# A change to a kernel

A Trainium2 kernel in raw Bass. Each change is traced through the code before it is run; then its result is given, and at the end why.

## The inputs

From the reference program:

~~~python
D_MODEL = 1024
BATCH = 1
SEQ = 512
DEPTH = 1
GRID_W = 64
CTX_LEN = 256
EPS = 1e-6
ROPE_BASE = 10000.0
Q_BLOCK = 128
N_MOD = 6
S5_WIDTH = D_MODEL // 4
S5_GROUP = 16
S5_GROUPS = S5_WIDTH // S5_GROUP
S5_STATE = 64
S5_DT_MIN = 0.001
S5_DT_MAX = 0.1
DIFF_HEADS = 4
DIFF_HEAD_DIM = 64
DIFF_V_DIM = 2 * DIFF_HEAD_DIM
DIFF_QK_WIDTH = DIFF_HEADS * 2 * DIFF_HEAD_DIM
DIFF_WIDTH = DIFF_HEADS * DIFF_V_DIM
DIFF_SCALE = DIFF_HEAD_DIM ** -0.5
MLA_HEADS = 4
MLA_Q_RANK = D_MODEL // 4
MLA_KV_RANK = D_MODEL // 8
MLA_NOPE = 64
MLA_ROPE = 32
MLA_V = 64
MLA_WIDTH = MLA_HEADS * MLA_V
MLA_SCALE = (MLA_NOPE + MLA_ROPE) ** -0.5
MIX_WIDTH = S5_WIDTH + DIFF_WIDTH + MLA_WIDTH
IN_SIZES = (S5_WIDTH, DIFF_QK_WIDTH, DIFF_QK_WIDTH, DIFF_WIDTH, MLA_Q_RANK, MLA_KV_RANK, MLA_ROPE)
IN_WIDTH = sum(IN_SIZES)
MOE_GROUPS = 4
MOE_PER_GROUP = 8
MOE_EXPERTS = MOE_GROUPS * MOE_PER_GROUP
MOE_TOP_K = 2
MOE_HIDDEN = D_MODEL // 2
kernel_name = "hybrid_s5_diffattn_mla_hmoe_dit"
~~~

The reference program's inputs, by name, type and shape:

~~~text
x: float32 [1, 512, 1024]
c: float32 [1, 1024]
ctx: float32 [1, 256, 1024]
c_ctx: float32 [1024]
w_mod: float32 [1, 1024, 6144]
b_mod: float32 [1, 6144]
norm_mix_g: float32 [1, 1024]
norm_ffn_g: float32 [1, 1024]
w_in: float32 [1, 1024, 2208]
s5_a_re: float32 [1, 2, 16, 64]
s5_a_im: float32 [1, 2, 16, 64]
s5_log_step: float32 [1, 2, 16]
s5_b_re: float32 [1, 2, 16, 64, 16]
s5_b_im: float32 [1, 2, 16, 64, 16]
s5_c_re: float32 [1, 2, 16, 16, 64]
s5_c_im: float32 [1, 2, 16, 16, 64]
s5_d: float32 [1, 256]
s5_w_glu: float32 [1, 256, 256]
s5_b_glu: float32 [1, 256]
diff_lambda: float32 [1, 4, 64]
diff_subln_g: float32 [1, 128]
mla_q_norm_g: float32 [1, 256]
mla_w_uq: float32 [1, 256, 384]
mla_kv_norm_g: float32 [1, 128]
mla_w_ukv: float32 [1, 128, 512]
w_out: float32 [1, 1024, 1024]
moe_w_group: float32 [1, 1024, 4]
moe_b_group: float32 [1, 4]
moe_w_router: float32 [1, 1024, 32]
moe_b_router: float32 [1, 32]
moe_w1: float32 [1, 32, 1024, 512]
moe_w3: float32 [1, 32, 1024, 512]
moe_w2: float32 [1, 32, 512, 1024]
final_norm_g: float32 [1024]
~~~

## The kernel

This version passes the check below. Parts that the changes do not touch are left out, as marked.

~~~python
import math
from contextlib import ExitStack
import concourse.bass as bass
from concourse import mybir
F32 = mybir.dt.float32
I32 = mybir.dt.int32
ALU = mybir.AluOpType
ACT = mybir.ActivationFunctionType
AX = mybir.AxisListType
P = 128
D = 1024
KD = D // P
# ... lines 13 to 15 left out
NLT = LAT // P
# ... lines 17 to 35 left out
TOPK = 2
NTRI = LAT * TOPK // 65
# ... lines 38 to 49 left out
    ins = [("in", Z_Q - S5W, S5W), ("in", Z_Q, 512), ("in", Z_K, 512), ("in", Z_M, Z_ALL - Z_M), ("in", Z_V, 512)]
    plan = mod(0) + ins + mod(1) + mod(2) + [("out", 0), ("out", 1)]
    return plan, [0, 1, 2, 0, 1, 2, 0, 1, 2] + [0, 1] * 4 + [2, 0]
def build(nc, a, out):
    ctx = ExitStack()
    sems = {}
    def sem(name):
        if name not in sems:
            sems[name] = ctx.enter_context(nc.semaphore(name))
        return sems[name]
# ... lines 60 to 66 left out
        def settle(self):
            self.eng.wait_ge(self.sem, self.n)
    with ctx:
        def sb(name, shape, dt=F32):
            return ctx.enter_context(nc.sbuf_tensor(name, shape, dt))
# ... lines 72 to 74 left out
        HTR = BIG[:, 12288:18432]
        QKV = sb("QKV", [P, 8192])
# ... lines 77 to 79 left out
        CST = sb("CST", [P, 3 * P])
        ident, ones, tri = CST[:, 0:P], CST[:, P:2 * P], CST[:, 2 * P:3 * P]
# ... lines 82 to 89 left out
        GM = sb("GM", [P, D])
# ... lines 91 to 96 left out
        sml = sb("sml", [P, 512])
# ... lines 98 to 106 left out
        epsb = sb("epsb", [P, 1])
# ... lines 108 to 117 left out
        PS = ctx.enter_context(nc.psum_tensor("PS", [P, 4096], F32))
        def bank(b, n=512, off=0):
            return PS[:, 512 * b + off:512 * b + off + n]
# ... lines 121 to 160 left out
        XN = QKV[:, 0:4096].rearrange("p (t d) -> p t d", t=NLT)
        lane1 = QKV[:, 6144:7168].rearrange("p (k t l) -> p k t l", k=TOPK, t=NLT)
        blk1 = QKV[:, 7168:7168 + 3 * NLT * NBLK].rearrange("p (t c b) -> p t c b", t=NLT, c=3)
        blk_of = [blk1[:, :, 0:2, :], S5Z[:, 11520:11520 + 2 * NLT * NBLK].rearrange("p (t c b) -> p t c b", t=NLT, c=2)]
        picked = lane1[:, 0].rearrange("p t l -> p (t l)")[:, 0:TOPK * NLT * NE].rearrange("p (k t e) -> p k t e", k=TOPK, t=NLT)
        GF = QKV[:, 4096:5120]
        fng = QKV[:, 5120:6144]
        ot1 = QKV[:, 6144:7168]
        hfT = HTR[:, 0:4096].rearrange("p (k t) -> p k t", k=KD)
        xhf = S5R[:, 0:4096].rearrange("p (t d) -> p t d", t=NLT)
        hg = MP[:, 6144:7168]
        hgT = QKV[:, 7168:8192].rearrange("p (k s) -> p k s", k=KD)
        ysb = QKV[:, 6144:7168]
        hid = GM[:, 0:512]
        hidT = GM[:, 512:1024].rearrange("p (k s) -> p k s", k=4)
        sg = wglu[:, :, :].rearrange("p k n -> p (k n)")
        rt = S5Z[:, 8192:11520]
        logit = rt[:, 0:144].rearrange("p (t e) -> p t e", t=NLT)
        rev = rt[:, 912:912 + NE]
        mask = rt[:, 144:272].rearrange("p (t e) -> p t e", t=NLT)
        oneh = rt[:, 272:528].rearrange("p (k t e) -> p k t e", k=TOPK, t=NLT)
        emsk = rt[:, 528:656].rearrange("p (t e) -> p t e", t=NLT)
        ra = rt[:, 656:784].rearrange("p (t e) -> p t e", t=NLT)
        rb = rt[:, 784:912].rearrange("p (t e) -> p t e", t=NLT)
        tri_inc, tri128 = rt[:, 1000:1032], rt[:, 1032:1064]
        fb_b, hb_b = rt[:, 1064:1192], rt[:, 1320:1448]
        fqh, endv, tots = rt[:, 2304:2307], rt[:, 2308:2311], rt[:, 2312:2315]
        nbt, left = rt[:, 1196:1200], rt[:, 1448:1449]
        cmpf, cmpq, cmph = rt[:, 1740:1740 + NBLK], rt[:, 2320:2320 + NBLK], rt[:, 1200:1200 + NBLK]
        triI128, rest128 = rt[:, 1504:1536], rt[:, 1536:1568]
        tdb, opp128, qb_b = rt[:, 2384:2512], rt[:, 2512:2544], rt[:, 2544:2672]
        cum = rt[:, 1640:1736].rearrange("p (t e) -> p t e", t=NLT - 1)
        virt, three, less1, kk, not_q, is_h, not_f, in_mix, in_q, quart, vw, vq = (
            rt[:, (1800 if i < 4 else 2424) + 64 * i:(1800 if i < 4 else 2424) + 64 * i + NBLK] for i in range(12))
        n3q, nq, n3f, end_q, n_fq, n_all, cq, cf = (rt[:, 2060 + i:2061 + i] for i in range(8))
        wexp, last2, lanes = rt[:, 1568:1569], rt[:, 1570:1571], rt[:, 3200:3328]
        goh = rt[:, 1260:1276].rearrange("p (t g) -> p t g", t=NLT)
        gra = rt[:, 1276:1292].rearrange("p (t g) -> p t g", t=NLT)
        gidxf = rt[:, 1292:1308].rearrange("p (t g) -> p t g", t=NLT)
        junk = S5R[:, 8960:9984]
        junk2 = HTR[:, 4096:5120]
        rp = MP[:, 5648:6672].rearrange("p (i n) -> p i n", i=4)
# ... lines 203 to 208 stand in the diff
        u_d = dram("u_d", [2 * P, CH, NCH])
        k_d = dram("k_d", [P, 2, KW])
        y_d = dram("y_d", [2 * P, CH, NCL])
        xh_d = dram("xh_d", [LAT, D])
        pair_d = dram("pair_d", [TOPK * LAT + 1, D])
        perm_d = dram("perm_d", [2, D])
        plan, slot_of = stream_plan()
        NL = len(plan)
        at = {what: n for n, what in enumerate(plan)}
        KH = KD // 2
        wbuf = [x.rearrange("p (m n) -> p m n", m=3) for x in (BIG[:, 0:12288], BIG[:, 12288:24576], S5Z[:, 0:12288])]
        def w13(side):
            return wbuf[side][:, 0:2].rearrange("p m (k h) -> p m k h", k=KD)
        def w2s(side):
            return wbuf[side][:, 2].rearrange("p (k d) -> p k d", k=4)
        def wslot(n, width=512):
            return W[:, slot_of[n], 0:KD * width].rearrange("p (k n) -> p k n", k=KD)
        def mslot(n):
            return W[:, slot_of[n], :].rearrange("p (k n) -> p k n", k=2)
        def before_in_slot(n):
            same = [m for m in range(n) if slot_of[m] == slot_of[n]]
            return same[-1] if same else None
        U_ORDER = (0, 2, 1, 3)
        ztiles = [("u", h) for h in U_ORDER]
        ztiles += [("q", t) for t in range(NCT, NT)] + [("k", t) for t in range(NT)] + [("m", t) for t in range(NT)]
        ztiles += [("v", t) for t in range(5)] + [("uq", 2), ("uq", 3), ("uq", 4), ("g", 0), ("g", 1), ("v", 5), ("uq", 5)]
        ztiles += [("kn", i) for i in range(4)] + [("nv", i) for i in range(3)]
        zi = {w: n for n, w in enumerate(ztiles)}
        turns = [w for w in ztiles if w[0] in ("q", "k", "m")] + [("uq", 2), ("uq", 3), ("kr", 0), ("uq", 4), ("uq", 5)]
        ti = {w: n for n, w in enumerate(turns)}
        blocks = [("d", h, t) for h in range(DH) for t in range(NLT)] + [("l", h, t) for h in range(MH) for t in range(NLT)]
        units = [(b, m) for b, w in enumerate(blocks) for m in range(2 if w[0] == "d" else 1)]
        unit0 = {b: min(u for u, (bb, _) in enumerate(units) if bb == b) for b in range(len(blocks))}
        NHD = DH + MH
        first_u = lambda b: unit0[b]
        last_u = lambda b: unit0[b] + (1 if blocks[b][0] == "d" else 0)
        ND = 2 * DH * NLT
        def unit_row(u):
            at0 = 1024 * (u % 3) if u < ND else 1024 * (u % 2)
            return PS[:, at0:at0 + TOK]
# ... lines 249 to 270 left out
        def _(sp):
            sp.dma_start(rows[R_C:R_C + 8], a["c"][0].rearrange("(r e) -> r e", e=P)).then_inc(sem("c_in"), 16)
            sp.dma_start(rows[R_CC:R_CC + 8], a["c_ctx"].rearrange("(r e) -> r e", e=P)).then_inc(sem("c_in"), 16)
            def load_tokens(t):
                src = a["ctx"][0, t * P:(t + 1) * P, :] if t < NCT else a["x"][0, (t - NCT) * P:(t - NCT + 1) * P, :]
                sp.dma_start(xs[:, t, :], src).then_inc(sem(f"tile_in{t}"), 16)
# ... lines 277 to 294 left out
            for t in range(NLT):
                sp.dma_start(XN[:, t, :], a["x"][0, t * P:(t + 1) * P, :]).then_inc(sem("xr_in"), 16)
            sp.dma_start(GF, a["b_mod"][0][F_G * D:(F_G + 1) * D].partition_broadcast(P)).then_inc(sem("gf_in"), 16)
            sp.wait_ge(sem("b7"), b7_n[("o", DH - 1)] + 1)
            sp.dma_start(fng, a["final_norm_g"].partition_broadcast(P)).then_inc(sem("fng_in"), 16)
# ... lines 300 to 361 left out
            for t in range(NLT):
                for k in range(TOPK):
                    sp.dma_start(yk_of[t][:, k, :], pair_d[k * LAT + t * P:k * LAT + (t + 1) * P, :]).then_inc(
                        sem(f"tile_in{t}"), 16)
            for t in range(NLT):
                sp.wait_ge(sem("fin"), t + 1)
                sp.dma_start(out[0, t * P:(t + 1) * P, :], XN[:, t, :]).then_inc(sem("out_done"), 16)
            sp.wait_ge(sem("out_done"), 16 * NLT)
        @block.gpsimd
        def _(pool):
            st = Chain(pool, "pool_steps")
            st(pool.memset(CST[:, 0:P], 0.0))
            st(pool.memset(ones, 1.0))
            st(pool.memset(epsb[:, :], EPS))
            st(pool.memset(held[:, :], 0.0))
            st.settle()
            pool.affine_select(out=ident, in_=ident, compare_op=ALU.not_equal, fill=1.0, base=0,
                               pattern=[[-1, P]], channel_multiplier=1).then_inc(sem("ident"), 1)
            st(pool.affine_select(out=tri, in_=ones, compare_op=ALU.is_gt, fill=0.0, base=0,
# ... lines 381 to 384 left out
            for half in range(2):
                r = slice(GRID_W * half, GRID_W * half + GRID_W)
# ... lines 387 to 399 left out
            pool.memset(epsb[:, :], EPS).then_inc(sem("consts"), 1)
# ... lines 401 to 412 left out
            small(GM[:, :], a["b_mod"][0][M_G * D:(M_G + 1) * D].partition_broadcast(P), "gm_in")
# ... lines 414 to 479 left out
            def scatter(b):
# ... lines 481 to 485 left out
                pool.indirect_dma_start(pair_d, bass.IndirectOffsetOnAxis(sidx[:, 0:1], 0), ysb, None,
                                        bounds_check=TOPK * LAT, oob_is_err=False).then_inc(sem("y_sc"), 16)
# ... lines 488 to 503 left out
        def _(pe):
            mm, tr = pe.matmul, pe.transpose
            pe.wait_ge(sem("ident"), 1)
            pe.wait_ge(sem("c_in"), 32)
            tr(bank(1, R_BMOD), rows[0:R_BMOD, :], ident[0:R_BMOD, 0:R_BMOD]).then_inc(sem("c_t"), 1)
            def ring_wait(n):
                pe.wait_ge(sem(f"ring_in{slot_of[n]}"), 16 * sum(slot_of[m] == slot_of[n] for m in range(n + 1)))
            def mod_rows(g, r, b):
                n = at[("mod", g, r)]
                ring_wait(n)
                for kk in range(2):
                    k = 2 * r + kk
                    for j in range(4):
                        ins = mm(PS[32 * j:32 * j + 32, 512 * b:512 * b + 512], silu_c[:, k, :],
                                 mslot(n)[:, kk, 512 * j:512 * j + 512], start=(k == 0), stop=(k == KD - 1))
                ins.then_inc(sem("mod_used"), 1)
            def turn_mod(g, b):
                pe.wait_ge(sem("modrow"), g + 1)
                for j in range(4):
                    ins = tr(bank(b, P, j * P), modrow_of[g][:, j * P:(j + 1) * P], ident)
                ins.then_inc(sem("modt"), 1)
            def turn_tokens(t):
# ... lines 526 to 529 left out
                for k in range(KD):
                    ins = tr(bank(2 * (t % 3) + k // 4, P, (k % 4) * P), xs[:, t, k * P:(k + 1) * P], ident)
# ... lines 532 to 535 left out
            tr(bank(0, NROW), rows[0:NROW, :], ident[0:NROW, 0:NROW]).then_inc(sem("cols_t"), 1)
            pe.wait_ge(sem("lsb"), 1)
            tr(bank(7, 16), lsb[:, :, :].rearrange("p g s -> p (g s)"), ident[0:16, 0:16]).then_inc(sem("ls_t"), 1)
# ... lines 539 to 553 left out
            for i in range(8):
                ins = tr(bank(6 + i // 4, P, (i % 4) * P), cn[:, i, :], ident)
# ... lines 556 to 567 left out
            def turn_tile(w):
# ... lines 569 to 574 left out
                if w[0] in ("q", "k"):
                    for h in range(DH):
                        ins = tr(bank(b, P, h * P), src[:, h * P:(h + 1) * P], ident)
                elif w[0] == "m":
                    lat = w[1] >= NCT
                    for j in range(0 if lat else 2, 3):
                        ins = tr(bank(b, P, j * P), src[:, j * P:(j + 1) * P], ident)
                else:
                    for h in range(MH):
                        ins = tr(PS[0:MQ, 512 * b + h * P:512 * b + (h + 1) * P], src[:, h * MQ:(h + 1) * MQ], ident)
                ins.then_inc(sem("turned"), 1)
            def turn_rope():
# ... lines 587 to 589 left out
                for t in range(NT):
                    ins = tr(PS[0:MR, 2048 + t * P:2048 + (t + 1) * P], KR[:, t, :], ident)
# ... lines 592 to 605 left out
            def project(kind, t):
                w = (kind, t)
                dst = z_bank(w)
                tok = slice(t * P, (t + 1) * P)
# ... lines 610 to 617 left out
                else:
                    pe.wait_ge(sem("turned_out"), ti[("m", t)] + 1)
                    lt = slice((t - NCT) * P, (t - NCT + 1) * P)
# ... lines 621 to 623 left out
            def s5_kernel(d):
# ... lines 625 to 630 left out
                for c in range(2):
                    for r in range(2):
                        for j in range(4):
                            q = 4 * c + j
                            ins = mm(PS[32 * j:32 * j + 32, 512 * 6 + c * P:512 * 6 + (c + 1) * P], BBar[:, r, q, :],
# ... lines 636 to 638 left out
            def s5_turn(d):
                pe.wait_ge(sem("pb"), d + 1)
                for c in range(4):
# ... lines 642 to 645 left out
                    for j in range(4):
                        r, q = divmod(4 * c + j, NPAIR)
                        ins = tr(bank(6 + c % 2, P, j * P), PB[:, r, q].rearrange("p i n -> p (i n)"), ident)
                    ins.then_inc(sem("pb_t"), 1)
            def s5_inputs(d, r):
                pe.wait_ge(sem("pbt"), 4 * (d + 1))
                pe.wait_ge(sem("u_in"), 16 * CH)
                for hq in range(2):
# ... lines 654 to 656 left out
                    for j in range(4):
                        q = 4 * hq + j
                        for g2 in range(2):
                            at0 = 512 * (6 + hq) + j * NCH
                            ins = mm(PS[NS * g2:NS * g2 + NS, at0:at0 + NCH],
                                     PBT[:, r, q, NS * g2:NS * g2 + NS], UU[:, 2 * q + g2, :], start=True, stop=True)
                    ins.then_inc(sem("bu"), 1)
            def s5_outputs(d):
# ... lines 665 to 674 left out
                for r in range(2):
                    for q in range(NPAIR):
                        for g2 in range(2):
                            s = slice(NS * g2, NS * g2 + NS)
# ... lines 679 to 772 left out
            def scores(u):
# ... lines 774 to 777 left out
                if kind == "d":
                    s, kt, qt = slice(DHD * m, DHD * m + DHD), KT, QT
                else:
                    s, kt, qt = slice(0, MQ), MKT, MQT
# ... lines 782 to 785 left out
            def turn_probs(b, dst, ks):
                for i, k in enumerate(ks):
                    kind, h, t = blocks[b]
                    src = pbuf[:, 2 * (b % 2) + (1 if kind == "d" else 0), :]
                    ins = tr(PS[:, dst + i * P:dst + (i + 1) * P], src[:, k * P:(k + 1) * P], ident)
# ... lines 791 to 814 left out
            def pair_values(hd, c):
                for k in range(NT):
                    for j in range(2):
                        v0 = MV * (hd - DH - 1 + j)
                        ins = mm(PS[MV * j:MV * j + MV, 3072:3584][:, c], MVV[:, k, v0:v0 + MV], pT[:, j, k, c],
                                 start=(k == 0), stop=(k == NT - 1))
                return ins
            def squares(h):
                bank7(("ss", h))
                pe.wait_ge(sem("sq"), h + 1)
                for t in range(NLT):
                    ins = mm(bank(7, 1, t), sq[:, t * P:(t + 1) * P], ones[:, 0:1], start=True, stop=True)
                ins.then_inc(sem("b7"), 1)
            def roots(h):
                bank7(("root", h))
                pe.wait_ge(sem("diag"), h + 1)
                mm(bank(7), ones, sq, start=True, stop=True).then_inc(sem("b7"), 1)
            def wide(term, half):
                bank7(("wide", term, half))
                q = 32 * (2 * (term % 2) + half)
                mm(bank(7), ones[q:q + 1, :], modrow_of[term // 2][q:q + 1, :], start=True, stop=True).then_inc(sem("b7"), 1)
# ... lines 836 to 858 left out
            for b in range(NBD, len(blocks)):
# ... lines 860 to 867 left out
                if b == 4 * (DH + 2):
                    pe.wait_ge(sem("pt_out"), turned_n(b - 1))
                    pair_values(DH + 1, slice(0, LAT)).then_inc(sem("o_l"), 1)
                if b == len(blocks) - 3:
                    pe.wait_ge(sem("b6_free"), 1)
                if b >= len(blocks) - 3:
                    t = b - len(blocks) + 3
                    pe.wait_ge(sem("pt_out"), turned_n(b - 1))
                    pair_values(NHD - 1, slice(t * P, (t + 1) * P))
                if b == len(blocks) - 1:
                    pe.wait_ge(sem("probs"), len(units) - 1)
                    ring_wait(at[("out", 0)])
                    out_part(0, range(KD - 1))
                turn_whole(b)
            wide(F_G, 0)
            out_part(1, range(KD - 1))
            wide(F_G, 1)
            pe.wait_ge(sem("pt_out"), turned_n(len(blocks) - 1))
            pair_values(NHD - 1, slice(3 * P, 4 * P)).then_inc(sem("o_l"), 1)
            out_part(2, range(KD - 1))
            pe.wait_ge(sem("b6_free"), 2)
            def turn_normed(t):
                pe.wait_ge(sem("xhf"), t + 1)
                if t >= 2:
                    pe.wait_ge(sem("hfT_a"), t - 1)
                    pe.wait_ge(sem("hfT_d"), t - 1)
                for k in range(KD):
                    ins = tr(bank(4 + 2 * (t % 2) + k // 4, P, (k % 4) * P), xhf[:, t, k * P:(k + 1) * P], ident)
                ins.then_inc(sem("xhf_tr"), 1)
            for i in range(3):
                out_part(i, (KD - 1,))
            for i in range(3, 2 * NLT):
                if i >= 4:
                    pe.wait_ge(sem("xn"), i - 3)
                if i == NLT:
                    ring_wait(at[("out", 1)])
                out_part(i, range(KD))
                if i > NLT:
                    turn_normed(i - NLT - 1)
            pe.wait_ge(sem("xn"), 5)
            for t in range(NLT):
                if t == NLT // 2:
                    turn_normed(NLT - 1)
                pe.wait_ge(sem("hfT_a"), t + 1)
                pe.wait_ge(sem("hfT_d"), t + 1)
                for k in range(KD):
# ... lines 914 to 922 stand in the diff
                ins = mm(PS[0:NE, 2560:2561], mask[:, t, :], ones[:, 0:1], start=(t == 0), stop=(t == NLT - 1))
            ins.then_inc(sem("cnt"), 1)
            mm(bank(6, P), tri, mask.rearrange("p t e -> p (t e)"), start=True, stop=False)
            warm(1)
            pe.wait_ge(sem("cum"), 1)
            mm(bank(6, 96, 32), ones, cum.rearrange("p t e -> p (t e)"), start=False, stop=False)
            mm(bank(4, P), ones, tri, start=True, stop=True)
            warm(1)
            pe.wait_ge(sem("nb"), 1)
            ends = PS[0:NE, 2568:2571]
            mm(PS[:, 2564:2567], ones[0:NE, :], fqh[0:NE, :], start=True, stop=True)
            mm(ends, tri_inc[0:NE, :], fqh[0:NE, :], start=True, stop=False)
            mm(ends[:, 1:2], ones[0:NE, 0:NE], fqh[0:NE, 0:1], start=False, stop=False)
            mm(ends[:, 2:3], ones[0:NE, 0:NE], fqh[0:NE, 0:1], start=False, stop=False)
            mm(ends[:, 2:3], ones[0:NE, 0:NE], fqh[0:NE, 1:2], start=False, stop=True).then_inc(sem("ends"), 1)
            mm(bank(6, P).rearrange("p (t e) -> p t e", t=NLT), fb_b[0:NE, :], tri128[0:NE, :].unsqueeze(1).to_broadcast([NE, NLT, NE]),
               start=False, stop=True)
            mm(bank(6, NE, 128), fb_b[0:NE, :], triI128[0:NE, :], start=True, stop=True)
            mm(bank(6, NE, 160), fb_b[0:NE, :], rest128[0:NE, :], start=True, stop=False)
            mm(bank(6, NE, 160), qb_b[0:NE, :], tri128[0:NE, :], start=False, stop=True)
            mm(bank(6, NE, 192), qb_b[0:NE, :], opp128[0:NE, :], start=True, stop=False)
            mm(bank(6, NE, 192), hb_b[0:NE, :], tri128[0:NE, :], start=False, stop=True)
            mm(bank(6, NE, 224), hb_b[0:NE, :], ident[0:NE, 0:NE], start=True, stop=True).then_inc(sem("place"), 1)
            warm(8)
            for k in range(TOPK):
                pe.wait_ge(sem("spread"), k + 1)
                for t in range(NLT):
                    ins = mm(bank(5, 2 * NBLK), lane1[:, k, t, :], blk_of[k][:, t].rearrange("p c b -> p (c b)"),
                             start=(k == 0 and t == 0), stop=(k == TOPK - 1 and t == NLT - 1))
                ins.then_inc(sem("filled"), 1)
            pe.wait_ge(sem("cmp"), 1)
            mm(PS[0:1, 3584:3584 + NBLK], ones[0:NE, 0:1], cmph[0:NE, :], start=True, stop=False)
            mm(PS[0:1, 3584:3584 + NBLK], wexp[0:NE, :], cmpq[0:NE, :], start=False, stop=False)
            mm(PS[0:1, 3584:3584 + NBLK], wexp[0:NE, :], cmpf[0:NE, :], start=False, stop=True).then_inc(sem("bt"), 1)
            warm(3)
            pe.wait_ge(sem("routed"), 1)
# ... lines 959 to 961 left out
            def turn_rows(b):
# ... lines 963 to 966 left out
                for k in range(KD):
                    ins = tr(bank(k // 4, P, (k % 4) * P), hg.rearrange("p (q k) -> p k q", k=KD)[:, k, :], ident)
                ins.then_inc(sem("hg_tr"), 1)
            def up(b, size, side, nth):
# ... lines 971 to 974 left out
                for piece in range(2):
                    pe.wait_ge(sem(f"w13_in{piece}{side}"), 32 * nth)
                    for k in range(KH * piece, KH * (piece + 1)):
                        if size == "quarter":
                            few = hgT[:, k, 64:128].rearrange("p (x b) -> p x b", b=2)[:, :, 0]
                            for n in range(4):
                                w, m = divmod(n, 2)
                                ins = mm(PS[32 * n:32 * n + 32, 1024:1280], few,
                                         w13(side)[:, w, k, 256 * m:256 * m + 256], start=(k == 0), stop=(k == KD - 1))
                            continue
                        for m in range(2):
                            if size == "half":
                                r = slice(64 * m, 64 * m + 64)
                                ins = mm(PS[r, 1024:1536].rearrange("p (m h) -> p m h", m=2), hgT[:, k, 64:128],
# ... lines 989 to 992 left out
            def turn_hid(b, size):
                pe.wait_ge(sem("hid"), b + 1)
                for k in range(4 if size == "full" else 2):
                    m, f = divmod(k, 2)
                    ins = tr(bank(4, P, k * P), hid[:, 256 * m:256 * m + 256].rearrange("p (q f) -> p f q", f=2)[:, f, :], ident)
                ins.then_inc(sem("hid_t"), 1)
            def down(b, size, side, nth):
                pe.wait_ge(sem("hidT"), b + 1)
                pe.wait_ge(sem(f"w2_in{side}"), 16 * nth)
                if not isinstance(b, int) or b >= 1:
                    pe.wait_ge(sem("ysb"), 2 * b)
                if size != "full":
                    for k in range(4):
                        for n in range(2):
                            ins = mm(PS[64 * n:64 * n + 64, 2560:3072], hidT[:, k % 2, 64 * (k // 2):64 * (k // 2) + 64],
                                     w2s(side)[:, k, 512 * n:512 * (n + 1)], start=(k == 0), stop=(k == 3))
                else:
                    for n in range(2):
                        for k in range(4):
                            ins = mm(bank(5 + n), hidT[:, k, :], w2s(side)[:, k, 512 * n:512 * (n + 1)], start=(k == 0), stop=(k == 3))
                ins.then_inc(sem("w2_used"), 1)
            def step(i, j, size, size_before):
                b, side = 3 * i - 2 + j, (1 + j) % 3
                up(b, size, side, i + 1 if j == 2 else i)
                turn_rows(b + 1)
                down(b - 1, size_before, j, i)
                turn_hid(b, size)
            warm(3)
            turn_rows(0)
            warm(2)
            up(0, "half", 0, 1)
            turn_rows(1)
            turn_hid(0, "half")
            with pe.Fori(1, mixed + 1) as i:
                step(i, 0, "half", "half")
                step(i, 1, "full", "half")
                step(i, 2, "quarter", "full")
            with pe.Fori(mixed + 1, small + 1) as i:
                for j in range(3):
                    step(i, j, "quarter", "quarter")
            with pe.Fori(small + 1, last + 1) as i:
# ... lines 1034 to 1039 stand in the diff
            def small(dst, src, name):
                act.dma_start(dst, src).then_inc(sem(name), 16)
            def vec(ap, n):
                return ap.rearrange("(r e) -> r e", e=P)[0:n]
            small(rows[R_BMOD:R_BMOD + 48], vec(a["b_mod"][0], 48), "rows_in")
            act.wait_ge(sem("c_cols"), 1)
            A(silu_t[:, :], cols[:, 0:16], ACT.Sigmoid).then_inc(sem("sig_c"), 1)
            small(rows[R_GMIX:R_GMIX + 8], vec(a["norm_mix_g"][0], 8), "rows_in")
            small(rows[R_GFFN:R_GFFN + 8], vec(a["norm_ffn_g"][0], 8), "rows_in")
            small(rows[R_SD:R_SD + 2], vec(a["s5_d"][0], 2), "rows_in")
            small(rows[R_BGLU:R_BGLU + 2], vec(a["s5_b_glu"][0], 2), "rows_in")
            small(rows[R_QN:R_QN + 2], vec(a["mla_q_norm_g"][0], 2), "rows_in")
            small(rows[R_KVN:R_KVN + 1], vec(a["mla_kv_norm_g"][0], 1), "rows_in")
            small(rows[R_SUB:R_SUB + 1], vec(a["diff_subln_g"][0], 1), "rows_in")
            small(rows[R_ARE:R_ARE + 16], a["s5_a_re"][0].rearrange("d (q g) p -> (d q) (g p)", g=2), "rows_in")
            small(rows[R_AIM:R_AIM + 16], a["s5_a_im"][0].rearrange("d (q g) p -> (d q) (g p)", g=2), "rows_in")
            act.wait_ge(sem("consts"), 1)
            ajk = Chain(act, "act_steps")
            def root_ms(src, n, dst, what, jnk):
                ajk(A(jnk, src, ACT.Square, accum_out=dst))
                ajk.settle()
                A(dst, dst, ACT.Sqrt, scale=1.0 / n, bias=epsb[:, 0:1]).then_inc(sem(what), 1)
            def mod_copy(g, b):
                act.wait_ge(sem("mod_used"), KD // 2 * (g + 1))
                A(modrow_of[g], bank(b), ACT.Copy).then_inc(sem("modrow"), 1)
            def squares_of(t):
                act.wait_ge(sem(f"tile_in{t}"), 16)
                root_ms(xs[:, t, :], D, sml[:, t:t + 1], "x_ms", junk)
            act.wait_ge(sem("turns"), 1)
            A(turn[:, 2], turn[:, 0], ACT.Sin, scale=TWO_PI_DOWN).then_inc(sem("rope_t"), 1)
            A(turn[:, 1], turn[:, 1], ACT.Sin, scale=TWO_PI_DOWN).then_inc(sem("rope_t"), 1)
            act.wait_ge(sem("ls_t"), 1)
            A(s5p[:, 0, :], bank(7, 16), ACT.Exp).then_inc(sem("step"), 1)
            act.wait_ge(sem("lam_s"), 1)
            A(sml[:, 490:492], sml[:, 490:492], ACT.Exp).then_inc(sem("lam_e"), 1)
            act.wait_ge(sem("ars"), 1)
# ... lines 1076 to 1095 left out
            def turn_out(w):
# ... lines 1097 to 1101 left out
                lt = slice((t - NCT) * P, (t - NCT + 1) * P)
                tok = slice(t * P, (t + 1) * P)
# ... lines 1104 to 1109 left out
                elif kind == "kr":
                    act.wait_ge(sem("y_out"), 16 * CH)
                    for h in range(MH):
                        ins = A(MKT[MN:MQ, h, :], PS[0:MR, 2048:2048 + TOK], ACT.Copy)
# ... lines 1114 to 1131 left out
            def squares_of_m(t):
# ... lines 1133 to 1139 left out
                if t >= NCT:
                    A(sml[:, 16 + t:17 + t], sml[:, 16 + t:17 + t], ACT.Sqrt, scale=1.0 / QRANK, bias=epsb[:, 0:1])
                A(sml[:, 24 + t:25 + t], sml[:, 24 + t:25 + t], ACT.Sqrt, scale=1.0 / KVRANK, bias=epsb[:, 0:1]).then_inc(
# ... lines 1143 to 1192 left out
            def probs_out(b, src0, ks, n):
# ... lines 1194 to 1201 left out
                A(pT[:, hd % 2, ks.start:ks.stop, t * P:(t + 1) * P],
                  PS[:, src0:src0 + len(ks) * P].rearrange("p (k q) -> p k q", k=len(ks)), ACT.Copy).then_inc(sem("pt_out"), 1)
# ... lines 1204 to 1238 left out
            for t in range(NLT):
                act.wait_ge(sem("xn"), NLT + t + 1)
                root_ms(XN[:, t, :], D, sml[:, 32 + t:33 + t], "xn_ms", junk2)
# ... lines 1242 to 1251 left out
            A(wts[:, 4, :], wts[:, 4, :], ACT.Exp).then_inc(sem("e_exp"), 1)
# ... lines 1253 to 1264 left out
                    ins = A(hgT[:, k, :], bank(0, P, k * P), ACT.Identity, scale=fcp[:, 0, k:k + 1], bias=fcp[:, 1, k:k + 1])
                ins.then_inc(sem("hgT_a"), 1)
            def silu(b, size):
                act.wait_ge(sem("w13_used"), 2 * b + 2)
                if not isinstance(b, int) or b >= 1:
                    act.wait_ge(sem("hid"), b)
                if size == "quarter":
                    A(sg[64:128, 0:256], PS[0:64, 1024:1280], ACT.Silu).then_inc(sem("sg"), 1)
                else:
                    n = 256 if size == "half" else 512
                    A(sg[:, 0:n], bank(2, n), ACT.Silu).then_inc(sem("sg"), 1)
            def hidden_T(b, size):
                act.wait_ge(sem("hid_t"), b + 1)
                if not isinstance(b, int) or b >= 1:
                    act.wait_ge(sem("w2_used"), b)
                if size == "quarter":
                    for f in range(2):
                        ins = A(hidT[:, f, :].rearrange("p (x b) -> p x b", b=2)[:, :, 0], bank(4, 64, P * f + 64), ACT.Copy)
                    ins.then_inc(sem("hidT"), 1)
                else:
                    n = 2 if size == "half" else 4
                    A(hidT[:, 0:n, :].rearrange("p k s -> p (k s)"), bank(4, n * P), ACT.Copy).then_inc(sem("hidT"), 1)
            def step(b, size):
                silu(b, size)
                rows_T(b + 1)
                hidden_T(b, size)
            act.wait_ge(sem("slots"), 2)
            rows_T(0)
            step(0, "half")
            with act.Fori(1, mixed + 1) as i:
                for j, size in enumerate(("half", "full", "quarter")):
                    step(3 * i - 2 + j, size)
            with act.Fori(mixed + 1, small + 1) as i:
                for j in range(3):
                    step(3 * i - 2 + j, "quarter")
            with act.Fori(small + 1, last + 1) as i:
# ... lines 1301 to 1308 stand in the diff
            st = Chain(dve, "dve_steps")
            tt, ts, stt, cp = V.tensor_tensor, V.tensor_scalar, V.scalar_tensor_tensor, V.tensor_copy
            def bc(ap, n, axis):
                x = ap.unsqueeze(axis)
                shape = list(x.shape)
                shape[axis] = n
                return x.to_broadcast(shape)
            def fraction(x, tmp):
                st(ts(tmp, x, MAGIC, MAGIC, ALU.add, ALU.subtract))
                st.settle()
                st(tt(x, x, tmp, ALU.subtract))
                st.settle()
            st(V.memset(silu_c[:, :, :], 0.0))
            st.settle()
            dve.wait_ge(sem("c_t"), 1)
            cp(cols[:, 0:R_BMOD], bank(1, R_BMOD)).then_inc(sem("c_cols"), 1)
            dve.wait_ge(sem("c_cols"), 1)
            dve.wait_ge(sem("sig_c"), 1)
            tt(silu_c[:, :, 0:2], silu_t[:, :].rearrange("p (v k) -> p k v", v=2),
               cols[:, 0:16].rearrange("p (v k) -> p k v", v=2), ALU.mult).then_inc(sem("silu_c"), 1)
            dve.wait_ge(sem("consts"), 1)
            st(cp(pos_f[:, :, :], pos_i[:, :, :]))
            st(cp(mul_f[:, :, :], mul_i[:, :, :]))
            st(cp(io_f[:, :], io_i))
            st(cp(tok_f[:, :], tok_i))
            st(V.memset(none[:, :], float(SLOT_NONE)))
            st.settle()
            st(V.memset(none[0:1, 0:1], 0.0))
            st(V.memset(none[0:1, 1:2], float(TOPK * LAT + 1)))
            st.settle()
            for axis in range(2):
                for f0, nf, o in ((0, 16, 16 * axis), (16, 8, 32 + 8 * axis)):
                    st(tt(turn[:, 0, :, o:o + nf], bc(pos_f[:, axis, :], nf, 2), bc(freq[:, f0:f0 + nf], NLT, 1), ALU.mult))
            st.settle()
            fraction(turn[:, 0], turn[:, 1])
            st(ts(turn[:, 1], turn[:, 0], 0.25, None, ALU.add))
            st.settle()
            fraction(turn[:, 1], turn[:, 2])
            cp(sml[:, 501:502], epsb[:, :]).then_inc(sem("turns"), 1)
# ... lines 1348 to 1392 left out
            for v in range(2):
                st(stt(gmc[:, :, v], modc[:, 8 * M_SC:8 * M_SC + 8, v], 1.0, cols[:, R_GMIX:R_GMIX + 8],
                       ALU.add, ALU.mult))
            st.settle()
            cp(sml[:, 500:501], epsb[:, :]).then_inc(sem("gmc"), 1)
# ... lines 1398 to 1405 left out
            ctv = PS[:, 3072:4096].rearrange("p (i q g n) -> p i q g n", i=8, q=4, g=2)
            for g2 in range(2):
                s = slice(NS * g2, NS * g2 + NS)
# ... lines 1409 to 1422 left out
            def s5_setup(d, between=lambda i: None):
# ... lines 1424 to 1435 left out
                cp(sml[:, 502:503], epsb[:, :]).then_inc(sem("ang"), 1)
# ... lines 1437 to 1471 left out
                for g2 in range(2):
                    s = slice(NS * g2, NS * g2 + NS)
                    for r in range(2):
                        st(cp(BBar[s, r, :, GRP * g2:GRP * (g2 + 1)], bb[r][s]))
                def times_powers(dst, x0, k0, nk, negate):
# ... lines 1477 to 1488 left out
                    if negate:
                        st(stt(dst[1].rearrange("p q k n -> p (q k n)"), a0.rearrange("p q k n -> p (q k n)"), -1.0,
# ... lines 1491 to 1499 left out
                cp(sml[:, 504:505], epsb[:, :]).then_inc(sem("cl"), 1)
                between(2)
                times_powers([PB[:, 0], PB[:, 1]], bb, k0, CH, False)
                cp(sml[:, 503:504], epsb[:, :]).then_inc(sem("pb"), 1)
# ... lines 1504 to 1508 left out
            def s5_scan(d):
# ... lines 1510 to 1547 left out
                cp(sml[:, 505:506], epsb[:, :]).then_inc(sem("hh"), 1)
# ... lines 1549 to 1572 left out
            def evacuate(w):
# ... lines 1574 to 1617 left out
                if n is not None:
                    cp(sml[:, 506:507], epsb[:, :]).then_inc(sem("qr"), 1)
                cp(sml[:, 507:508], epsb[:, :]).then_inc(sem("z_free"), 1)
# ... lines 1621 to 1644 left out
            for h in range(2):
                st(stt(YT[:, h], UT[:, h, :, NCC:], cols[:, R_SD + h:R_SD + h + 1], YT[:, h], ALU.mult, ALU.add))
# ... lines 1647 to 1660 left out
            cp(sml[:, 511:512], epsb[:, :]).then_inc(sem("qr"), 1)
# ... lines 1662 to 1664 left out
            for mo in range(2):
# ... lines 1666 to 1668 left out
                cp(sml[:, 509 + mo:510 + mo], epsb[:, :]).then_inc(sem("z_free"), 1)
# ... lines 1670 to 1677 left out
            stt(gfc[:, :], modc[:, 8 * F_SC:8 * F_SC + 8, 0], 1.0, cols[:, R_GFFN:R_GFFN + 8], ALU.add,
# ... lines 1679 to 1682 left out
            def combine(b):
# ... lines 1684 to 1698 left out
                stt(p1, p1, sml[:, 209 + u:210 + u], p0, ALU.mult, ALU.add).then_inc(sem("pc"), 1)
            def diagonal(h):
                dve.wait_ge(sem("b7"), b7_n[("root", h - 1) if h >= 1 else ("ss", DH - 1)] + 1)
                tt(sq.rearrange("p (t n) -> p t n", t=NLT), bc(ident, NLT, 1), bc(ssq[:, NLT * h:NLT * h + NLT], P, 2),
                   ALU.mult).then_inc(sem("diag"), 1)
            def sums_of_squares(h):
# ... lines 1705 to 1713 left out
                cp(sml[:, 508:509], epsb[:, :]).then_inc(sem("ssq"), 1)
            def add_wide(term, half):
                dve.wait_ge(sem("b7"), b7_n[("wide", term, half)] + 1)
                dve.wait_ge(sem("gm_in" if term == M_G else "gf_in"), 16)
                g = (GM if term == M_G else GF)[:, 512 * half:512 * half + 512]
# ... lines 1719 to 1722 left out
            for b in range(len(blocks)):
# ... lines 1724 to 1739 left out
                if b in root_at:
                    h = root_at[b]
                    dve.wait_ge(sem("b7"), b7_n[("root", h)] + 1)
                    stt(mix[:, 2 + h, :], mix[:, 2 + h, :], sml[:, 494:495], bank(7), ALU.mult, ALU.mult).then_inc(
# ... lines 1744 to 1750 left out
            def add_mixer(i):
                half, t = divmod(i, NLT)
                c = slice(512 * half, 512 * half + 512)
                dve.wait_ge(sem("op"), i + 1)
                tmp = ot1[:, 512 * (i % 2):512 * (i % 2) + 512]
                st(tt(tmp, bank(i % 4), GM[:, c], ALU.mult))
                st.settle()
                tt(XN[:, t, c], XN[:, t, c], tmp, ALU.add).then_inc(sem("xn"), 1)
# ... lines 1759 to 1761 left out
            for t in range(NLT):
# ... lines 1763 to 1766 left out
                ts(xhf[:, t, :], XN[:, t, :], sml[:, 36 + t:37 + t], None, ALU.mult).then_inc(sem("xhf"), 1)
# ... lines 1768 to 1774 left out
            st(ts(tri_inc[0:NE, :], ident[0:NE, 0:NE], 1.0, None, ALU.mult))
# ... lines 1776 to 1778 left out
            st(ts(wexp[0:NE], ident[0:NE, NE - 1:NE], -float(NE), 1.0, ALU.mult, ALU.add))
# ... lines 1780 to 1788 left out
            st(stt(vw, three, -3.0, io_f[:, :], ALU.mult, ALU.add))
# ... lines 1790 to 1795 left out
            st(tt(last2[0:NE], ident[0:NE, NE - 2:NE - 1], ident[0:NE, NE - 1:NE], ALU.add))
# ... lines 1797 to 1803 left out
            def first_max(dst, x, n, top, tmp):
# ... lines 1805 to 1810 left out
                st(V.tensor_reduce(wts[:, 7, :], tmp, AX.X, ALU.max))
                st.settle()
                st(tt(dst, bc(rev[:, 0:n], NLT, 1), bc(wts[:, 7, :], n, 2), ALU.is_equal))
                st.settle()
            gl, el = logit[:, :, 0:NGR], logit[:, :, NGR:]
            first_max(goh, gl, NGR, wts[:, 2, :], gra)
            tt(gra, gl, bc(wts[:, 2, :], NGR, 2), ALU.subtract).then_inc(sem("g_in"), 1)
# ... lines 1818 to 1823 left out
            first_max(oneh[:, 0], emsk, NE, wts[:, 5, :], ra)
            st(stt(emsk, oneh[:, 0], -2e30, emsk, ALU.mult, ALU.add))
            st.settle()
            first_max(oneh[:, 1], emsk, NE, wts[:, 6, :], ra)
            tt(mask, oneh[:, 0], oneh[:, 1], ALU.add).then_inc(sem("mask"), 1)
            tt(wts[:, 4, :], wts[:, 6, :], wts[:, 5, :], ALU.subtract).then_inc(sem("e_in"), 1)
# ... lines 1830 to 1835 left out
            cnt = PS[0:NE, 2560:2561]
# ... lines 1837 to 1841 left out
            st(tt(fqh[0:NE, 0:1], left[0:NE], ident[0:NE, 0:1], ALU.max))
            st.settle()
            st(stt(left[0:NE], fqh[0:NE, 0:1], -float(P), cnt, ALU.mult, ALU.add))
            st(cp(fb_b[0:NE, :], fqh[0:NE, 0:1].to_broadcast([NE, P])))
            st.settle()
            st(stt(fqh[0:NE, 2:3], left[0:NE], 32.0, last2[0:NE], ALU.is_gt, ALU.max))
            st.settle()
            st(stt(fqh[0:NE, 1:2], left[0:NE], 0.0, fqh[0:NE, 2:3], ALU.is_gt, ALU.is_gt))
# ... lines 1850 to 1853 left out
            st(cp(tots, PS[:, 2564:2567]))
            st(cp(endv[0:NE], PS[0:NE, 2568:2571]))
# ... lines 1856 to 1863 left out
            st(stt(vw, not_f, tf, kk, ALU.mult, ALU.add))
# ... lines 1865 to 1877 left out
            st(stt(cq, n3q, 1.0, nq, ALU.add, ALU.subtract))
            st(stt(vw, is_h, nq, vw, ALU.mult, ALU.add))
# ... lines 1880 to 1882 left out
            st(stt(vq, in_q, cq, less1, ALU.mult, ALU.add))
            st(tt(cf, tf, cq, ALU.add))
            st.settle()
            st(stt(virt, vw, cf, vq, ALU.subtract, ALU.add))
            st.settle()
            st(stt(vw, virt, n_fq, quart, ALU.is_ge, ALU.mult))
            st.settle()
            st(stt(virt, vw, 256.0, virt, ALU.mult, ALU.add))
# ... lines 1891 to 1907 left out
            pos, blk = rb[:, 0:TOPK, 0:NLT], rb[:, TOPK:2 * TOPK, 0:NLT]
            st(tt(picked, oneh, bc(emsk, TOPK, 1), ALU.mult))
# ... lines 1910 to 1916 left out
            st(stt(pos, blk, -float(P), pos, ALU.mult, ALU.add))
            st.settle()
            dve.wait_ge(sem("e_exp"), 3)
            for k in range(TOPK):
# ... lines 1921 to 1928 left out
                cp(sml[:, 508 + k:509 + k], epsb[:, :]).then_inc(sem("spread"), 1)
# ... lines 1930 to 1933 left out
            dve.wait_ge(sem("filled"), TOPK)
# ... lines 1935 to 1938 left out
            lower, upper = slice(0, 64), slice(64, 128)
            st(stt(slots[lower, :, 0], empty[upper], none[upper, 0:1], got[upper, 0, :], ALU.mult, ALU.add))
            stt(slots[upper, :, 0], empty[lower], none[lower, 0:1], got[lower, 0, :], ALU.mult, ALU.add).then_inc(sem("slots"), 1)
            st(stt(row, empty, none[:, 1:2], got[:, 1, :], ALU.mult, ALU.add))
            st.settle()
            stt(slots[:, :, 1], row, -1.0, got[:, 0, :], ALU.add, ALU.add).then_inc(sem("slots"), 1)
            dve.wait_ge(sem("g_exp"), 1)
            dve.wait_ge(sem("e_exp"), 1)
            st(V.tensor_reduce(wts[:, 3, :], gra, AX.X, ALU.add))
            st(ts(wts[:, 2, :], wts[:, 4, :], 1.0, None, ALU.add))
            st.settle()
            st(tt(wts[:, 3, :], wts[:, 3, :], wts[:, 2, :], ALU.mult))
            st.settle()
            st(V.reciprocal(wts[:, 0, :], wts[:, 3, :]))
            st.settle()
            st(tt(wts[:, 1, :], wts[:, 4, :], wts[:, 0, :], ALU.mult))
            st(stt(left[0:1], tf[0:1], -2.0, n_all[0:1], ALU.mult, ALU.add))
            st(stt(n3q[0:1], n3q[0:1], 1.0 / 3.0, tf[0:1], ALU.mult, ALU.add))
# ... lines 1957 to 1971 left out
            ts(btab[:, 0:NBLK], PS[0:1, 3584:3584 + NBLK], float(NE - 1), None, ALU.min).then_inc(sem("routed"), 1)
# ... lines 1973 to 1983 left out
            def hidden(b, size):
                dve.wait_ge(sem("sg"), b + 1)
                if size == "quarter":
                    tt(hid[64:128, 0:256], sg[64:128, 0:256], PS[64:128, 1024:1280], ALU.mult).then_inc(sem("hid"), 1)
                elif size == "half":
                    tt(hid[:, 0:256], sg[:, 0:256], bank(2, 256, 256), ALU.mult).then_inc(sem("hid"), 1)
                else:
                    tt(hid, sg, bank(3), ALU.mult).then_inc(sem("hid"), 1)
            def results(b, size):
                dve.wait_ge(sem("w2_used"), b + 1)
                if not isinstance(b, int) or b >= 1:
                    dve.wait_ge(sem("y_sc"), 16 * b)
                for n in range(2):
                    c = slice(512 * n, 512 * n + 512)
                    if size != "full":
                        r = slice(64 * n, 64 * n + 64)
                        tt(ysb[0:64, c], PS[r, 2560:3072], GF[r, c], ALU.mult).then_inc(sem("ysb"), 1)
                    else:
                        tt(ysb[0:64, c], PS[64:128, 2560 + 512 * n:3072 + 512 * n], GF[64:128, c], ALU.mult)
                        tt(ysb[64:128, c], PS[0:64, 2560 + 512 * n:3072 + 512 * n], GF[0:64, c], ALU.mult).then_inc(sem("ysb"), 1)
            def step(b, size, size_before):
                hidden(b, size)
                rows_T(b + 1)
                results(b - 1, size_before)
            rows_T(0)
            hidden(0, "half")
            rows_T(1)
            with dve.Fori(1, mixed + 1) as i:
                step(3 * i - 2, "half", "half")
                step(3 * i - 1, "full", "half")
                step(3 * i, "quarter", "full")
            with dve.Fori(mixed + 1, small + 1) as i:
                for j in range(3):
                    step(3 * i - 2 + j, "quarter", "quarter")
            with dve.Fori(small + 1, last + 1) as i:
                for j in range(3):
                    step(3 * i - 2 + j, "half", "half")
            results(3 * last, "half")
            def last_root(t):
                dve.wait_ge(sem("f_ms"), t + 1)
# ... lines 2024 to 2042 stand in the diff
        "moe_b_group", "moe_w_router", "moe_b_router", "moe_w1", "moe_w3", "moe_w2", "final_norm_g"]
def kernel(**inputs):
    import numpy as _np
    import concourse.bacc as _bacc
    from concourse import mybir as _mybir
    from concourse.bass_utils import run_bass_kernel_spmd as _run
    nc = _bacc.Bacc("TRN2", target_bir_lowering=False, num_devices=1)
    arrays, args = {}, {}
    for name in _INS:
        v = _np.ascontiguousarray(inputs[name])
        arrays[f"in_{name}"] = v
        args[name] = nc.dram_tensor(f"in_{name}", v.shape, _mybir.dt.from_np(v.dtype), kind="ExternalInput").ap()
    out = nc.dram_tensor("out", (1, LAT, D), F32, kind="ExternalOutput").ap()
    build(nc, args, out)
    r = _run(nc, [arrays], core_ids=[0])
    return r.results[0]["out"]
~~~

## The check

Each version is built for the chip and then run in the instruction-level simulator with its race detector on. The run must end, and the outputs must be finite and agree with the reference within bounds. A version can fail by a data race, a semaphore race, a deadlock, NaN or inf, wrong values, a read of memory that it has not written, or a refusal by the build. The simulator fills memory that was never written with NaN and refuses most reads of bytes that still belong to an earlier tile.

## Change 1, to the kernel above

~~~diff
--- before.py
+++ after.py
@@ -203,6 +203,8 @@
         jk = MP[:, 6672:6928]
         wts = sb("wts", [P, 8, NLT])
         fcp = sb("fcp", [P, 2, KD])
+        diag = GM[:, 0:512].rearrange("p (t k c) -> p t k c", t=NLT // 2, k=TOPK)
+        sum_of = {0: PS[:, 3072:4096], 2: PS[:, 1024:2048]}
         yk_of = [buf[:, 2048 * i:2048 * i + 2048].rearrange("p (k d) -> p k d", k=TOPK) for buf in (MP, HTR) for i in range(2)]
         def dram(name, shape, dt=F32):
             return nc.dram_tensor(name, shape, dt).ap()
@@ -914,9 +916,9 @@
                     ins = mm(bank(0, NGR + NE, t * (NGR + NE)), hfT[:, k, t * P:(t + 1) * P], wrt[:, k, :],
                              start=(k == 0), stop=(k == KD - 1))
             ins.then_inc(sem("logits"), 1)
-            def warm(n):
+            def warm(n, b=3):
                 for _ in range(n):
-                    mm(bank(3, 3 * P), ones, CST[:, 0:3 * P], start=True, stop=True)
+                    mm(bank(b, 3 * P), ones, CST[:, 0:3 * P], start=True, stop=True)
             warm(5)
             pe.wait_ge(sem("mask"), 1)
             for t in range(NLT):
@@ -1034,6 +1036,19 @@
                 for j in range(3):
                     step(i, j, "half", "half")
             down(3 * last, "half", 0, last + 1)
+            warm(12, 7)
+            pe.wait_ge(sem("gates"), 1)
+            for t in sum_of:
+                for n in range(2):
+                    c = slice(512 * n, 512 * n + 512)
+                    mm(sum_of[t][:, c], ident, XN[:, t, c], start=True, stop=False)
+            for t in sum_of:
+                pe.wait_ge(sem(f"tile_in{t}"), 16 + 16 * TOPK)
+                for k in range(TOPK):
+                    for n in range(2):
+                        c = slice(512 * n, 512 * n + 512)
+                        ins = mm(sum_of[t][:, c], diag[:, t // 2, k, :], yk_of[t][:, k, c], start=False, stop=(k == TOPK - 1))
+                ins.then_inc(sem("summed"), 1)
         @block.scalar
         def _(act):
             A = nc.scalar.activation
@@ -1301,8 +1316,8 @@
                 for j in range(3):
                     step(3 * i - 2 + j, "half")
             for t in range(NLT):
-                act.wait_ge(sem("x_out"), t + 1)
-                root_ms(XN[:, t, :], D, sml[:, 40 + t:41 + t], "f_ms", junk2)
+                act.wait_ge(sem("summed" if t in sum_of else "x_out"), t // 2 + 1)
+                root_ms(sum_of[t] if t in sum_of else XN[:, t, :], D, sml[:, 40 + t:41 + t], "f_ms", junk2)
         @block.vector
         def _(dve):
             V = nc.vector
@@ -2024,19 +2039,30 @@
                 V.reciprocal(sml[:, 44 + t:45 + t], sml[:, 40 + t:41 + t]).then_inc(sem("f_root"), 1)
             def finish(t):
                 dve.wait_ge(sem("f_root"), t + 1)
-                stt(XN[:, t, :], XN[:, t, :], sml[:, 44 + t:45 + t], fng, ALU.mult, ALU.mult).then_inc(sem("fin"), 1)
-            dve.wait_ge(sem("fng_in"), 16)
-            for t in range(NLT):
+                stt(XN[:, t, :], sum_of[t] if t in sum_of else XN[:, t, :], sml[:, 44 + t:45 + t], fng, ALU.mult, ALU.mult).then_inc(
+                    sem("fin"), 1)
+            def add_pairs(t):
                 dve.wait_ge(sem(f"tile_in{t}"), 16 + 16 * TOPK)
                 y0, y1 = yk_of[t][:, 0, :], yk_of[t][:, 1, :]
                 st(stt(XN[:, t, :], y0, wts[:, 0, t:t + 1], XN[:, t, :], ALU.mult, ALU.add))
                 st.settle()
                 stt(XN[:, t, :], y1, wts[:, 1, t:t + 1], XN[:, t, :], ALU.mult, ALU.add).then_inc(sem("x_out"), 1)
-                if t >= 1:
-                    last_root(t - 1)
-                    finish(t - 1)
-            last_root(NLT - 1)
-            finish(NLT - 1)
+            for t in sum_of:
+                for k in range(TOPK):
+                    st(ts(diag[:, t // 2, k, :], ident, wts[:, k, t:t + 1], None, ALU.mult))
+            st.settle()
+            cp(sml[:, 510:511], epsb[:, :]).then_inc(sem("gates"), 1)
+            dve.wait_ge(sem("fng_in"), 16)
+            add_pairs(1)
+            last_root(0)
+            finish(0)
+            last_root(1)
+            finish(1)
+            add_pairs(3)
+            last_root(2)
+            finish(2)
+            last_root(3)
+            finish(3)
 _INS = ["x", "c", "ctx", "c_ctx", "w_mod", "b_mod", "norm_mix_g", "norm_ffn_g", "w_in", "s5_a_re", "s5_a_im",
         "s5_log_step", "s5_b_re", "s5_b_im", "s5_c_re", "s5_c_im", "s5_d", "s5_w_glu", "s5_b_glu", "diff_lambda",
         "diff_subln_g", "mla_q_norm_g", "mla_w_uq", "mla_kv_norm_g", "mla_w_ukv", "w_out", "moe_w_group",
~~~

### Trace

1. The hunks, in order.
 - Names: `diag` is a view of GM[:, 0:512]; `sum_of` maps 0 to PS 3072:4096 (banks 6, 7) and 2 to PS 1024:2048 (banks 2, 3).
 - `warm` gains a bank argument, default 3.
 - PE tail: twelve warm matmuls to bank 7, a wait on `gates`, four identity matmuls reading XN tiles 0 and 2, then eight matmuls of `diag` with `yk_of`, incrementing `summed`.
 - ACT tail: waits `summed` or `x_out` at t // 2 + 1 and squares PSUM or XN.
 - DVE `finish`: reads `sum_of[t]` for tiles 0 and 2.
 - DVE tail: `add_pairs` for tiles 1 and 3 only; writes `diag`; a marker to sml column 510 increments `gates`; new order of roots and finishes.

2. Shapes. NLT is 4 and TOPK is 2, so "p (t k c)" with t=2 and k=2 gives c=128, exactly 512 columns. `diag[:, t // 2, k, :]` is [128, 128] for t = 0 and 2. Each `sum_of[t][:, c]` is 512 fp32, one whole bank. PS, GM and `ident` exist before these names. No SBUF space is added.

3. Does `diag` overwrite live data? `hid = GM[:, 0:512]` is the same memory; `hidT` is the other half. The last writer of `hid` is DVE `hidden(3*last)`, and its reader is PE `turn_hid(3*last)`. DVE then runs `results(3 * last, "half")`, which waits `w2_used` at 3*last+1. That comes from PE's `down(3 * last, ...)`, issued after `turn_hid`, and the Trainium skill on TensorE says matmuls start and complete in program order. So the transposes have finished before `diag` is written. PE also waited `hid`, which orders the older DVE write too. Closed by the `w2_used` wait.

4. Are the weights settled? `diag` reads wts[:, 0] and wts[:, 1]. The reciprocal has `st.settle()` after it. The product into wts[:, 1] goes through `st`, and lines 1957 to 1971, which follow it, are unseen. But `routed` is incremented by a later DVE instruction, PE waits `routed` before its block work, and DVE waits on `w2_used` from that work. With DVE's strict FIFO queue, that is an order through another engine. Scalars are [P, 1] SBUF operands, legal for `ts`. The four `ts` writes are disjoint, then settle, then the marker increments `gates` to 1. Column 510 was last a `z_free` marker, long before.

5. Bank 7 for the new warm matmuls, issued before `gates`. The last content is the block table at PS[0:1, 3584:...]. DVE reads it in `ts(btab...)` with `routed`, and PE waited `routed`. The `wide` and `root` readers on DVE stand earlier on the same queue. Full-size `down` uses banks 5 and 6, never 7. Nothing reads bank 7 while the warm group runs; `warm` stays within 384 columns and reads CST, which is constant by then.

6. Banks 6, 2 and 3 at the identity matmuls.
 - Bank 6: read by DVE for "full" results, earlier than `gates` on that queue.
 - Bank 2: read by ACT `silu` and by DVE `hidden`. DVE waited `sg` at b+1, so the ACT read of the last block precedes `gates`.
 - Bank 3: read by DVE `hidden` for full blocks, again before `gates`.
 The extra `turn_rows(3*last+1)` leaves banks 0 and 1 to be read by `rows_T`, and the hidden transposes use bank 4; neither is touched here. No collision.

7. Accumulation flags. The start matmuls go to banks 6, 7, 2, 3, one each. Does a later start clear an open group? The skill's PSUM page gives the cleared region as one 2 KiB bank over the written quadrants. Each group owns its bank on all four quadrants, so none is cleared by another. Then k=0 and k=1 add with start=False, stop on k=1. The sum is XN + w0*y0 + w1*y1, as in the old code; `diag` is symmetric, so the transposed stationary operand changes nothing.

8. Could zero times NaN appear? A diagonal matmul reads all 128 rows of the moving operand. `yk_of[t][:, k, :]` is filled by a DMA of pair_d rows k*512 + t*128 onward, all of which are real pairs; row 1024, the dump row, is not loaded. The scatter waits before those loads are in lines left out, and the diff does not touch them. XN is finite already. No unwritten byte enters.

9. Are the inputs ordered for PE? For XN, the writes of `add_mixer` raise `xn` to 8, ACT waits up to 8 for `xn_ms`, and DVE acts on those roots before routing, so `gates` covers them. For yk, `tile_in0` counts 16 for `xs` plus 32 for the two pair loads, 48 = 16 + 16*TOPK; likewise `tile_in2`. Only the full total is awaited, so no partial count can pass it.

10. XN overwritten while PE reads? `finish(0)` writes XN[:, 0, :]. It waits `f_root` 1, behind `last_root(0)` on `f_ms` 1, behind ACT on `summed` 1. `summed` sits on the eighth matmul in queue order (four identity and four `diag`), later than all the XN reads. `add_pairs(1)` and `add_pairs(3)` write XN tiles 1 and 3, which PE does not read. Tile 2 needs `summed` 2.

11. Trips of the tail.
 - t=0: ACT waits `summed` ≥ 1.
 - t=1: ACT waits `x_out` ≥ 1, from `add_pairs(1)`.
 - t=2: `summed` ≥ 2.
 - t=3: `x_out` ≥ 2, from `add_pairs(3)`.
 DVE issues `add_pairs(1)`, then blocks on `f_ms` 1. That depends on PE, whose inputs are `gates` (already sent) and SP's loads. Then `f_ms` 2 needs `x_out` 1, sent. Next `add_pairs(3)` runs, and `f_ms` 3 and 4 follow. `fin` rises in order 0, 1, 2, 3, matching SP's `t + 1`. No cycle.

12. Engine rules and PSUM overlap. ACT's Square reads 1024 fp32 across two banks; the skill's advanced details allow one instruction to read several banks. `finish` has one PSUM tensor input and `fng` in SBUF, within the one-PSUM-input limit. ACT reads banks 6 and 7 while PE writes 2 and 3, different banks. DVE reads 6 and 7 only after `f_ms`, when ACT's Square has been settled. `junk2`, at HTR 4096:5120, lies in `wbuf[1]` but past `yk_of[3]`; ACT writes it after `summed`, when PE has finished with the weights.

13. Waits dropped: DVE no longer waits `tile_in0` or `tile_in2`, but it no longer reads those buffers either; PE carries the waits. `fng_in` stays before the first `finish`.

14. Weighing: no fault is found. The riskiest access is the write of `diag` over `hid`, closed by `dve.wait_ge(sem("w2_used"), b + 1)`; next is the XN overwrite in `finish`, closed through `summed`. What remains is the unseen lines and the total of semaphores, raised by two. The forecast is that the version will pass.

Verdict before the run: it passes the check (chance of passing: 88 in 100).

### Result

The version passed the check. It also gave the right result on a Trainium2 chip.

## Why change 1 passed

A near version failed with a data race:

~~~text
RaceCondition: Single-core race (core 0)
READ(GM) without proper synchronization with prior op WRITE(GM) which is DVE instruction #1056, but this READ is only synchronized with DVE instructions through #1055.
Prior Instruction I-5414 : DVE TensorScalarPtr out=[dt.float32@GM_set:[[1024, 128], [1, 128]]] in=[dt.float32@CST_set:[[384, 128], [1, 128]], dt.float32@wts_set:[[32, 128], [1, 1]]] op0=AluOpType.mult reverse0=False op1=AluOpType.bypass reverse1=False apply_transpose=False is_tensor_scalar_addr=False is_scalar_tensor_tensor=False is_tensor_tensor_scan=False negate_second_output=False  update:S[dve_steps]++1
[cut]
~~~

From that version to this one:

~~~diff
--- before.py
+++ after.py
@@ -1038,5 +1038,5 @@
             down(3 * last, "half", 0, last + 1)
             warm(12, 7)
-            pe.wait_ge(sem("diag"), 1)
+            pe.wait_ge(sem("gates"), 1)
             for t in sum_of:
                 for n in range(2):
@@ -2052,5 +2052,5 @@
                     st(ts(diag[:, t // 2, k, :], ident, wts[:, k, t:t + 1], None, ALU.mult))
             st.settle()
-            cp(sml[:, 510:511], epsb[:, :]).then_inc(sem("diag"), 1)
+            cp(sml[:, 510:511], epsb[:, :]).then_inc(sem("gates"), 1)
             dve.wait_ge(sem("fng_in"), 16)
             add_pairs(1)
~~~

The riskiest access is PE reading `diag`, which DVE writes into GM immediately beforehand. The order rests on `pe.wait_ge(sem("gates"), 1)`, paired with one marker `cp` issued after four `ts` writes and `st.settle()`. A count orders a read only if no earlier increment can meet it; the code's own semaphore counts decide this.

The near version used the name `diag`. `sem(name)` returns the existing semaphore for a known name, and `diagonal(h)` had already raised that one, as `roots(h)` waits for `h + 1`. So a wait for 1 was already met and held nothing back. The message names the prior write as a DVE TensorScalarPtr into GM from CST and `wts`, #1056, with the read synchronized only through #1055. The reader is cut; it is likely a `diag` matmul. The `tile_in` waits likely bring order through the last `results` write, which stands just before the `diag` writes, but no further. Swapping both names to `gates` is the only difference, and it removes the early increments.

The other new reads hold too: `finish(0)` overwrites XN tile 0 only behind `f_root`, `f_ms` and `summed`, and `summed` sits on the eighth matmul, after all four XN reads.

The trace in hindsight. The forecast was right. Steps 3, 4 and 10 carry it: `w2_used` frees `hid`, the settle and marker publish `diag`, and `summed` protects XN. The gap is in steps 4 and 11, which take `gates` as starting from zero and never ask whether the name was already incremented; that was exactly the near version's fault. No other `gates` is printed, and the result settles it for the left-out lines. Step 4 rests partly on lines 1957 to 1971, and step 8 on the left-out scatter waits before the pair loads. The run also settles step 14's doubt about two more semaphores: the version built and gave the right result on the chip.

To carry over. When a change adds a handoff through a semaphore looked up by name, search every earlier increment of that name and recount the wait from the value already reached, above all where a new buffer shares its name with an older step.
